# A change to a kernel

A Trainium2 kernel in raw Bass. Each change is traced through the code before it is run; then its result is given, and at the end why.

## The inputs

From the reference program:

~~~python
D_MODEL = 1024
BATCH = 1
SEQ = 512
DEPTH = 1
D_MIX = D_MODEL
ATTN_HEAD_DIM = 64
ATTN_HEADS = (D_MIX // 2) // ATTN_HEAD_DIM
ATTN_KV_HEADS = 2
ATTN_WIDTH = ATTN_HEADS * ATTN_HEAD_DIM
ATTN_KV_WIDTH = ATTN_KV_HEADS * ATTN_HEAD_DIM
WINDOW = 128
BLOCK = 128
ROPE_THETA = 10000.0
GLA_HEADS = 4
GLA_WIDTH = D_MIX - ATTN_WIDTH
GLA_DV = GLA_WIDTH // GLA_HEADS
GLA_DK = GLA_DV // 2
GLA_QK_WIDTH = GLA_HEADS * GLA_DK
GLA_GATE_RANK = 16
GLA_GATE_TAU = 16.0
GLA_CHUNK = 64
D_FF = 2816
PLE_DIM = 256
EPS = 1e-6
IN_SIZES = (ATTN_WIDTH, ATTN_KV_WIDTH, ATTN_KV_WIDTH,
            GLA_QK_WIDTH, GLA_QK_WIDTH, GLA_WIDTH, GLA_GATE_RANK, GLA_WIDTH)
D_IN = sum(IN_SIZES)
DEPTH_2 = 2
MEM_LEN = 256
BLOCK_Q = 128
CONV_W = 3
CONV_CH = D_MODEL // 2
DIFF_HEADS = 4
DIFF_HEAD_DIM = 64
DIFF_V_DIM = 2 * DIFF_HEAD_DIM
DIFF_QK = DIFF_HEADS * 2 * DIFF_HEAD_DIM
DIFF_WIDTH = DIFF_HEADS * DIFF_V_DIM
EVEN_IN = 3 * CONV_CH + 2 * DIFF_QK + DIFF_WIDTH
SB_HEADS = 16
def setup_inputs(seed=0):
    out = dict(first_inputs(seed))
    for name, value in second_inputs(seed + 1).items():
        if name != "x":
            out[name + "_2"] = value
    return out
def setup_inputs(seed=0):
    import zlib
    import numpy as np
    out = dict(_drawn_inputs(seed))
    spreads = {}
    factors = {'q_norm': 8.0,
     'k_norm': 7.386,
     'attn_sinks': 8.0,
     'ple_gate_norm': 4.704,
     'norm_xattn_2': 8.0,
     'norm_mem_2': 8.0,
     'norm_ffn_2': 3.997,
     'even_q_gain_2': 7.149,
     'even_k_gain_2': 7.4,
     'even_subln_2': 6.174,
     'x_q_gain_2': 8.0,
     'x_k_gain_2': 8.0}
    for name, (base, spread) in spreads.items():
        noise = np.random.default_rng([zlib.crc32(name.encode()), seed]).standard_normal(out[name].shape)
        drawn = base * np.exp(spread * noise) if base else spread * noise
        out[name] = __import__('jax').numpy.asarray(drawn.astype(out[name].dtype))
    for name, factor in factors.items():
        out[name] = (out[name] * factor).astype(out[name].dtype)
    return out
~~~

## The kernel

This version passes the check below. Parts that the changes do not touch are left out, as marked.

~~~python
from contextlib import ExitStack
import concourse.bass as bass
import numpy as np
from concourse import mybir
P = 128
SEQ = 512
D = 1024
KT = D // P
DFF = 2816
FT = DFF // P
EPS = 1e-6
NEG = -1e30
TILES = 16
SLAB = TILES * P
NB = SEQ // P
# ... lines 16 to 23 left out
MLP_SLABS = sum(GROUPS) + DOWN * len(GROUPS)
MIX1_SLABS = 10
MIX1_FIRST = 6
# ... lines 27 to 31 left out
AT_MIX1 = AT_MLP1 + MLP_SLABS
# ... lines 33 to 41 left out
SLABS = AT_CONV1 + MLP_SLABS
PIECES = 4
TRI = 10 * P
FAR = 3 * P
# ... lines 46 to 52 stand in the diff
CROSS_ITEMS = [(h, half) for h in range(4) for half in range(2)]
SQUARES_MIX1 = 4 + 1 + 4
SQUARES_EVEN = 4 + 4 + 4
SQUARES_CROSS = KT + KT
# ... lines 57 to 95 left out
    def done(self, sem):
        k = sem.name
        self.n[k] = self.n.get(k, 0) + 1
        self.eng.wait_ge(sem, self.i * self.per.get(k, 0) + self.n[k])
# ... lines 100 to 107 left out
def build(nc, wstream, gains, conv_w, lam_in, base, rope, later, gla_masks, alibi, gate_up,
          x_in, p_in, mem_in, out):
    ctx = ExitStack()
    with ctx:
        def sb(name, shape, dt=FP32, scope=ctx):
            return scope.enter_context(nc.sbuf_tensor(name, shape, dt))
        def sem(name):
            return ctx.enter_context(nc.semaphore(name))
# ... lines 116 to 120 left out
        op_hi = sb("op_hi", [P, KT, SEQ], FP32R)
        op_lo = sb("op_lo", [P, KT, SEQ], FP32R)
# ... lines 123 to 127 left out
        ident, ones, halves = cbase[:, 0, :], cbase[:, 1, :], cbase[:, 2, :]
# ... lines 129 to 134 left out
        sq = sb("sq", [P, 2, SEQ])
# ... lines 136 to 141 left out
        sums = sb("sums", [P, SEQ])
        tmp = sb("tmp", [P, SEQ])
        ident_r = sb("ident_r", [P, P], FP32R)
        neg_sinks = sb("neg_sinks", [P, 8])
        def gcol(name, k=0, n=1):
            return g_sb[:, GAIN[name] + k:GAIN[name] + k + n]
# ... lines 148 to 159 left out
        with ExitStack() as s:
            m1_gq = sb("m1_gq", [P, 2, SEQ], FP32, s)
            m1_gk = sb("m1_gk", [P, 2, SEQ], FP32, s)
            m1_gv = sb("m1_gv", [P, NB, SEQ], FP32, s)
            m1_gog = sb("m1_gog", [P, 4, SEQ], FP32, s)
            m1_b = sb("m1_b", [P, 2, SEQ], FP32, s)
            m1_q = sb("m1_q", [P, 4, SEQ], FP32, s)
            m1_la = sb("m1_la", [P, 2, SEQ], FP32, s)
            gl_end = sb("gl_end", [P, 2, NB], FP32, s)
            with ExitStack() as t:
                m1_gup = sb("m1_gup", [16, 2, P], FP32, t)
                m1_k = sb("m1_k", [P, SEQ], FP32, t)
                m1_band = sb("m1_band", [P, 2 * P], FP32R, t)
                m1_v = sb("m1_v", [P, NB, P], FP32, t)
# ... lines 174 to 179 stand in the diff
                gl_state = sb("gl_state", [P, NB - 1, 2, P], FP32, t)
                gl_a = sb("gl_a", [P, 2, 8, P], FP32, t)
                gl_pad = sb("gl_pad", [P, 2 * P], FP32, t)
                gl_mask = sb("gl_mask", [P, (MASKED - 1) * P // 4], FP32, t)
        with ExitStack() as s:
            pl_g = sb("pl_g", [P, 2, SEQ], FP32, s)
        with ExitStack() as s:
# ... lines 187 to 189 left out
            ev_v = sb("ev_v", [P, NB, SEQ], FP32, s)
# ... lines 191 to 212 left out
        ps = ctx.enter_context(nc.psum_tensor("ps", [P, 8, SEQ], FP32))
# ... lines 214 to 221 left out
        slab_done = sem("slab_done")
        acc_free = sem("acc_free")
# ... lines 224 to 242 left out
        rs_ready = sem("rs_ready")
        rs_used = sem("rs_used")
        v_step = sem("v_step")
# ... lines 246 to 250 left out
        pt_ready = sem("pt_ready")
        pt_copied = sem("pt_copied")
        pv_ready = sem("pv_ready")
# ... lines 254 to 261 stand in the diff
        silu_ready = sem("silu_ready")
        gl_e_ready = sem("gl_e_ready")
        gl_x_ready = sem("gl_x_ready")
        gl_kend_ready = sem("gl_kend_ready")
# ... lines 266 to 296 left out
        aux = {k: sem("landed_" + k) for k in
# ... lines 298 to 313 left out
        def acc_rows(c):
            b = pair_of(c)
            return ps[:, b:b + 2, :].rearrange("p b (r n) -> p (b r) n", r=2)
# ... lines 317 to 324 left out
        def gl_decay(l):
            return m1_la if l % 2 else sq
        def gl_turned(t, n):
# ... lines 328 to 333 stand in the diff
            return 2 * (at % 2)
        rs_emb = rs[:, 0, :]
        def emb_bank(o):
            b = pair_of(AT_EMB)
            return ps[:, [b, b + 1, 5, 6, 7][o % 5], :]
        def query_bank(job):
            return 6 + job % 2
# ... lines 341 to 357 left out
        block = ctx.enter_context(nc.Block())
        @block.sync
        def _(sp):
            sp.dma_start(g_sb[:], gains).then_inc(gains_landed, 16)
            for q in range(4):
                sp.dma_start(piece_of_slab(w_raw[:, 0, :], q), piece_of_slab(wstream[0], q)
                             ).then_inc(piece_landed[0][q], 16)
                sp.dma_start(x[:, 2 * q:2 * q + 2, :].rearrange("p k n -> p (k n)"),
                             x_in[:, 2 * q * SEQ:(2 * q + 2) * SEQ]).then_inc(x_landed[q], 16)
            for q in range(PIECES):
                sp.dma_start(piece_of_slab(w_raw[:, 1, :], q), piece_of_slab(wstream[1], q)
                             ).then_inc(piece_landed[1][q], 16)
            sp.dma_start(cbase[:].rearrange("p a b -> p (a b)"), base).then_inc(base_landed, 16)
            pairs = (SLABS - 2) // 2
            with sp.Fori(0, pairs) as i:
                for c in range(2):
                    sp.wait_ge(w_ready, 2 * i + (c + 1))
                    sp.dma_start(w_raw[:, c, :],
                                 wstream[bass.ds(2 * i + (c + 2), 1)].rearrange("a p n -> (a p) n")
                                 ).then_inc(w_landed[c], 16)
            for s in range(2 + 2 * pairs, SLABS):
                sp.wait_ge(w_ready, s - 1)
                sp.dma_start(w_raw[:, s % 2, :], wstream[s]).then_inc(w_landed[s % 2], 16)
            for d in range(DOWN - 1):
                sp.wait_ge(acc_free, SLABS - DOWN + d + 3)
                sp.dma_start(out[:, 2 * d * SEQ:(2 * d + 2) * SEQ],
                             x[:, 2 * d:2 * d + 2, :].rearrange("p k n -> p (k n)")).then_inc(out_written, 16)
            for j in range(2):
                k = KT - 2 + j
                if j:
                    sp.wait_ge(acc_free, SLABS + 2)
                else:
# ... lines 390 to 405 stand in the diff
                    if pieces and k % 2 == 0:
                        if k < KT - 2:
                            pe.wait_ge(piece_ready, (PIECES - 1) * c + k // 2 + 1)
                        else:
# ... lines 410 to 416 stand in the diff
                        mm = mm_(o, w_lo[:, c % 4, w], hi[:, k, 0:cols], start=False, stop=(k == kt - 1))
# ... lines 418 to 435 stand in the diff
                bank = JOB_BANKS[n["job"] % 2] if bank is None else bank
                for k in range(tiles):
                    pe.wait_ge(sq_ready, n["sq"] + 1)
                    mm_(ps[:, bank, 0:cols], mat, sq[:, n["sq"] % 2, 0:cols],
                        start=(k == 0), stop=(k == tiles - 1)).then_inc(sq_summed, 1)
                    n["sq"] += 1
                n["job"] += 1
            def sum_rows(cols=SEQ, columns=True):
                n["xsq"] += KT
                pe.wait_ge(xsq_used, n["xsq"])
                if n["norm"]:
                    pe.wait_ge(rs_x_ready, n["norm"])
                if n["job"]:
                    pe.wait_ge(rs_ready, n["job"])
# ... lines 450 to 456 left out
            def sum_pair():
                pe.wait_ge(rs_ready, n["job"] - 1)
                n["pair"] += 1
                pe.wait_ge(sq_added, n["pair"])
# ... lines 461 to 464 left out
            def by_halves(c, kt, half, hi=h_hi, lo=h_lo, last=False):
                start_slab(c)
                for j in range(2):
# ... lines 468 to 474 left out
                    mm.then_inc(slab_done if j else half, 1)
            def embeddings(c):
                start_slab(c)
                pe.wait_ge(p_cut, 2)
                for o in range(KT):
# ... lines 480 to 486 left out
                    mm.then_inc(emb_done if o < KT - 1 else slab_done, 1)
            def mlp(at, emb=False):
                def up(c, off=0, wait=None, pieces=False):
                    to_features(c, off, wait=wait, pieces=pieces)
                def down(c, size, off, h, emb=False):
                    for d in range(DOWN):
                        if c + d == SLABS - 1:
                            by_halves(c + d, size, half_done)
                        else:
                            to_features(c + d, off, h_hi, h_lo, size, wait=(h_ready, h) if d == 0 else None)
                        if emb and d == 0:
                            sum_rows(columns=False)
                up(at, wait=(op_ready, n["op"]), pieces=(at == 0))
# ... lines 500 to 514 left out
            def project(at, memory=False, first=0):
                for d in range(first, DOWN):
                    to_features(at + d, wait=(op_ready, n["op"]) if d == 0 else None, last=(d == DOWN - 1))
# ... lines 518 to 520 left out
            def quarter_features(c, q, halves_first=False):
# ... lines 522 to 531 left out
                if q == 3:
                    mm.then_inc(slab_done, 1)
            def eighth_features(c, e):
# ... lines 535 to 542 left out
                if e == 7:
                    mm.then_inc(slab_done, 1)
            def eighth_positions(c, e):
                if e == 0:
                    start_slab(c)
                r = e // 2
                wh = w_hi[:, c % 4, :].rearrange("p (k n) -> p k n", k=KT)
                wl = w_lo[:, c % 4, :].rearrange("p (k n) -> p k n", k=KT)
                o = acc_rows(c)[:, r, :]
                for k in range(KT // 2 * (e % 2), KT // 2 * (e % 2 + 1)):
                    xh, xl = op_hi[:, k, r * P:(r + 1) * P], op_lo[:, k, r * P:(r + 1) * P]
                    mm_(o, xh, wh[:, k, :], start=(k == 0), stop=False)
                    mm_(o, xl, wh[:, k, :], start=False, stop=False)
                    mm = mm_(o, xh, wl[:, k, :], start=False, stop=(k == KT - 1))
                if e == 7:
                    mm.then_inc(slab_done, 1)
            def attention(slabs, items, score_parts, p_blocks, outputs, turn_banks, between, scored=None):
                i0, N, T = n["it"], len(items), len(turn_banks)
                pe.wait_ge(rs_used, n["job"])
                for i in range(N + 3):
# ... lines 563 to 574 left out
                    if 2 <= i <= N + 1:
                        pe.wait_ge(p_ready, i0 + i - 1)
                        if i == 2:
                            pe.wait_ge(acc_free, slabs + 2)
                        if i - 2 >= T:
                            pe.wait_ge(pt_copied, i0 + i - 1 - T)
                        for b, src in enumerate(p_blocks(i0 + i - 2, *items[i - 2])):
                            mm = nc.tensor.transpose(ps[:, turn_banks[(i - 2) % T], b * P:(b + 1) * P], src, ident)
                        mm.then_inc(pt_ready, 1)
                    if i >= 3:
                        pe.wait_ge(pt_copied, i0 + i - 2)
# ... lines 586 to 624 stand in the diff
                lo = max(b - 1, 0) * P
                w = (b + 1) * P - lo
# ... lines 627 to 634 stand in the diff
                return [m1_s[:, it % 3, j, a * P:(a + 1) * P] for j in range(2) for a in range(2 if b else 1)]
            def slide_out(it, t, b):
                w = 2 if b else 1
                if b == 0 and t >= 1:
                    pe.wait_ge(slide_copied, t)
                for a in range(w):
                    for j in range(2):
                        mm = mm_(ps[64 * j:64 * j + 64, 3, b * P:(b + 1) * P],
                                 m1_v[:, b - w + 1 + a, 64 * j:64 * j + 64],
# ... lines 644 to 650 stand in the diff
            attention(AT_MIX1 + MIX1_FIRST, SLIDE_ITEMS, slide_scores, slide_blocks, slide_out, [2],
                      slide_between)
            pe.wait_ge(slide_copied, 4)
            pe.wait_ge(e_ready, n["it"])
            def gl_products(l, beside):
                q, k = [(m1_gq, m1_gk), (gl_q, m1_la)][l] if l <= 1 else (gl_q, gl_k)
                if l > 0:
                    pe.wait_ge(gl_qk_ready, l)
                for bp in range(2):
# ... lines 660 to 663 left out
                    elif bp:
                        pe.wait_ge(gl_s_ready, NB - 1)
# ... lines 666 to 697 left out
            pe.wait_ge(acc_free, AT_MIX1 + MIX1_SLABS + 2)
# ... lines 699 to 715 left out
            def half_features(c, upper):
# ... lines 717 to 728 left out
                if upper:
                    mm.then_inc(slab_done, 1)
# ... lines 731 to 743 left out
            to_features(AT_PLE, wait=(op_ready, n["op"]))
# ... lines 745 to 750 left out
            for d in range(4):
                to_features(c + d, wait=(op_ready, n["op"]) if d == 0 else None)
# ... lines 753 to 776 left out
            def out_tile(c, k, first=False, last=False):
# ... lines 778 to 783 left out
                if last:
                    mm.then_inc(slab_done, 1)
            def head_sum(h):
                pe.wait_ge(sq_ready, n["sq"] + 1)
# ... lines 788 to 793 left out
            def diff_scored(i):
                if i in (8, 12):
                    head_sum(i // 4 - 2)
                elif i in (10, 14):
                    pe.wait_ge(rs_ready, n["job"])
# ... lines 799 to 831 left out
            def cross(at, layer):
# ... lines 833 to 835 left out
                def project_keys(h):
                    c = at + KEY_SLABS[h]
                    if h >= 2:
                        pe.wait_ge(rs_ready, n["job"] - (h == 3))
# ... lines 840 to 854 left out
                def project_values(h, rows=(0, 1)):
# ... lines 856 to 862 left out
                    wh = w_hi[:, c % 4, :].rearrange("p (k n) -> p k n", k=KT)
                    wl = w_lo[:, c % 4, :].rearrange("p (k n) -> p k n", k=KT)
                    for r in rows:
                        o = ps[:, values, r * 256:(r + 1) * 256]
                        for k in range(KT):
                            xh, xl = cr_mhi[:, k, r * P:(r + 1) * P], cr_mlo[:, k, r * P:(r + 1) * P]
# ... lines 869 to 979 left out
            def stick_exponent(t, u):
                pe.wait_ge(softplus_cut, 3 * t + u + 1)
                for j in range(2):
                    for kb in UNITS[u]:
                        z = block_at(kb)[1]
                        for b in range(kb, NB):
                            (of, at), w = block_at(b), SEQ - b * P
                            a0 = z + (b - kb) * P
                            _, hi, lo = unit_parts(t, of)
# ... lines 989 to 1028 left out
        def _(act):
            done = Signals(act).done
            n = {"sq": 0, "job": 0, "tile": 0, "it": 0, "h": 0, "conv": 0, "summed": 0, "xsq": 0, "norm": 0,
                 "used": 0}
            f_ = nc.scalar.activation
            def high(c, off=0, half=0):
                if c >= SLABS:
                    return
                act.wait_ge(w_landed[c % 2], 16 * half + 16 * (c // 2))
                if c >= 4:
                    act.wait_ge(slab_done, off + (c - 3))
                elif c == 3:
                    act.wait_ge(slab_done, off + 1)
                f_(w_hi[:, c % 4, :], w_raw[:, c % 2, :], ACT.Copy).then_inc(w_hi_ready, 1)
            def logs_and_exps():
                nc.scalar.preload_act_table_set("natural_log_exp_and_others")
            def load(name, dst, src):
                act.dma_start(dst, src).then_inc(aux[name], 16)
            def square(src):
                if n["sq"] >= 2:
                    act.wait_ge(sq_summed, n["sq"] - 1)
                f_(sq[:, n["sq"] % 2, 0:src.shape[1]], src, ACT.Square).then_inc(sq_ready, 1)
# ... lines 1051 to 1058 left out
            def inverse_rms(size, cols=SEQ, tiles=1, bank=None, src=None):
                n["summed"] += tiles
                act.wait_ge(sq_summed, n["summed"])
                if n["job"] >= 2:
                    act.wait_ge(rs_used, n["job"] - 1)
# ... lines 1064 to 1069 left out
                f_(o, src, ACT.Ln, bias=gcol("eps"), scale=1.0 / size).then_inc(a_step, 1)
                done(a_step)
                f_(o, o, ACT.Exp, scale=-0.5).then_inc(rs_ready, 1)
                n["job"] += 1
            def square_sum(src, to=sq):
                if n["xsq"] >= 2:
                    act.wait_ge(xsq_used, n["xsq"] - 1)
                f_(to[:, n["xsq"] % 2, 0:src.shape[1]], src, ACT.Square).then_inc(xsq_ready, 1)
                n["xsq"] += 1
            def norm_x(name, at, early):
                def high_part(k):
                    f_(op_hi[:, k, :], x[:, k, :], ACT.Copy, scale=gcol(name, k)).then_inc(op_hi_ready, 1)
# ... lines 1082 to 1110 left out
            def inverse_rms_x(row=rs_x, columns=rs_col[:, 0:NB]):
                n["norm"] += 1
                act.wait_ge(sums_summed, n["norm"])
# ... lines 1114 to 1116 left out
                for dst, src in pairs:
                    f_(dst, src, ACT.Ln, bias=gcol("eps"), scale=1.0 / D).then_inc(a_step, 1)
# ... lines 1119 to 1122 left out
            def mlp(at, conv=False, emb=False):
# ... lines 1124 to 1126 left out
                def finish_up(c, f, i):
                    if conv:
                        act.wait_ge(scaled_ready, 8 * i + (n["h"] + f + 1))
                        act.wait_ge(h_ready, 8 * i + (n["h"] + f))
                        for j in range(2):
# ... lines 1132 to 1134 left out
                            f_(conv_buf[:, j, :], u_buf[:, j, :], ACT.Copy, scale=tap).then_inc(tap_ready, 1)
# ... lines 1136 to 1154 left out
                if emb:
                    high(AT_EMB + 3)
                    for o in range(KT):
                        if o < KT - 1:
                            act.wait_ge(emb_done, o + 1)
                        else:
                            act.wait_ge(slab_done, AT_EMB + 1)
                        square_sum(emb_bank(o))
                        if o < KT - 1:
                            f_(pl_e[:, o, :], emb_bank(o), ACT.Copy).then_inc(emb_kept, 1)
# ... lines 1165 to 1174 left out
            def memory_high(layer):
                act.wait_ge(aux[f"mem{layer}"], 16)
# ... lines 1177 to 1217 left out
            for q in range(PIECES):
# ... lines 1219 to 1222 left out
                for k in range(2 * q, 2 * q + 2):
                    f_(op_hi[:, k, :], x[:, k, :], ACT.Copy, scale=gcol("ffn1", k)).then_inc(op_hi_ready, 1)
# ... lines 1225 to 1228 left out
            high(2)
            act.wait_ge(base_landed, 16)
            f_(ident_r[:], ident, ACT.Copy).then_inc(ident_ready, 1)
            mlp(AT_MLP1)
            norm_x("mix", AT_MIX1, True)
            load("m1_c", m1_c[:], rope)
            load("gup", m1_gup[:], gate_up)
            c = AT_MIX1
            high(c + 3)
# ... lines 1238 to 1244 stand in the diff
                inverse_rms(64)
            high(c + 5)
            for t in range(2, 4):
                square_made(m1_q[:, t, :], c + 1)
            for t in range(2):
                inverse_rms(64)
# ... lines 1251 to 1258 stand in the diff
            done(a_step)
# ... lines 1260 to 1265 stand in the diff
            def to_start():
                f_(m1_la[:], m1_b[:], ACT.Exp)
                f_(gl_end[:], m1_b[:].rearrange("p t (b n) -> p t b n", n=P)[:, :, :, P - 1], ACT.Exp
                   ).then_inc(gl_x_ready, 1)
            def to_end(t):
                if t == 0:
                    act.wait_ge(gl_e_ready, 1)
                for b in range(NB):
                    at = slice(b * P, (b + 1) * P)
                    ins = f_(m1_la[:, t, at], m1_b[:, t, at], ACT.Exp, scale=-1.0,
# ... lines 1276 to 1292 left out
            def gl_cornered(l):
                half = 1 << (l - 1)
                for bp in range(2):
# ... lines 1296 to 1298 left out
                    for j in range(0, P, 2 * half):
                        rows = slice(j // 32 * 32, j + half)
# ... lines 1301 to 1308 left out
            act.wait_ge(acc_free, AT_MIX1 + MIX1_SLABS + 2)
# ... lines 1310 to 1337 left out
            def mixer_high(k):
                f_(op_hi[:, k, :], x[:, k, :], ACT.Copy, scale=gcol("mix0", k)).then_inc(op_hi_ready, 1)
# ... lines 1340 to 1364 left out
            act.wait_ge(aux["bias"], 16)
# ... lines 1366 to 1446 left out
            act.wait_ge(aux["taps0"], 16)
# ... lines 1448 to 1450 left out
            for d in range(12):
# ... lines 1452 to 1454 left out
                elif d == 6:
                    act.wait_ge(aux["od_mask"], 16)
                    f_(od_later[:], od_mask[:], ACT.Copy).then_inc(later_ready, 1)
            def soft(t, u):
                buf, _, _ = unit_parts(t, u)
# ... lines 1460 to 1467 left out
            act.wait_ge(slab_done, AT_ODD + ODD_SLABS)
# ... lines 1469 to 1488 left out
        def _(dve):
# ... lines 1490 to 1504 left out
                ins = v.scalar_tensor_tensor(dst, src, gain, rs[:, n["job"] % 2, 0:cols], ALU.mult, ALU.mult)
# ... lines 1506 to 1550 left out
            def rs_rows(rows, n_cols, c0=0):
                return rs_col[:, c0:c0 + rows].unsqueeze(2).to_broadcast([P, rows, n_cols])
            def head_norm(tiles, gains_, cols=SEQ):
                for i, (tile, g) in enumerate(zip(tiles, gains_)):
                    apply(tile, tile, g, cols, last=(i == len(tiles) - 1))
# ... lines 1556 to 1566 left out
            def keep(c, dsts, scale=None):
                dve.wait_ge(slab_done, c + 1)
                for j, dst in enumerate(dsts):
                    rows = dst.shape[0]
                    if scale is None:
                        ins = v.tensor_tensor(dst, acc(c, j)[0:rows, :], rs_x[0:rows, :], ALU.mult)
                    else:
                        ins = v.scalar_tensor_tensor(dst, acc(c, j), scale, rs_x[:], ALU.mult, ALU.mult)
                    if j == len(dsts) - 1:
                        ins.then_inc(acc_free, 1)
                        done(acc_free)
                    else:
                        ins.then_inc(v_step, 1)
                        done(v_step)
            def keep_rows(c, dst, cols=256):
                dve.wait_ge(slab_done, c + 1)
                v.tensor_tensor(dst, acc_rows(c)[:, :, 0:cols], rs_rows(NB, cols), ALU.mult).then_inc(acc_free, 1)
                done(acc_free)
            def low(c, off=0):
                if c >= SLABS:
                    return
                dve.wait_ge(w_hi_ready, off + (c + 1))
                v.tensor_tensor(w_lo[:, c % 4, :], w_raw[:, c % 2, :], w_hi[:, c % 4, :].bitcast(FP32),
                                ALU.subtract).then_inc(w_ready, 1)
            def update_and_norm(c, name, scale=1.0, early=False, first=0, beside=None):
# ... lines 1592 to 1599 left out
                if name is None:
                    for j in range(2):
                        k = KT - 2 + j
                        if j:
                            dve.wait_ge(slab_done, SLABS)
# ... lines 1605 to 1610 left out
            def mlp(at, name, conv=False, scale=0.5, emb=False):
                def up(c, f, i):
                    dve.wait_ge(slab_done, 12 * i + (c + 1))
# ... lines 1614 to 1630 left out
                    else:
                        v.tensor_tensor(sil[:, c % 2, :], acc(c, 0), rs_x[:], ALU.mult).then_inc(scaled_ready, 1)
                        done(scaled_ready)
                        v.tensor_tensor(tmp[:], acc(c, 1), rs_x[:], ALU.mult).then_inc(acc_free, 1)
# ... lines 1635 to 1637 left out
                    v.tensor_tensor(tmp[:], sil[:, c % 2, :], value, ALU.mult).then_inc(v_step, 1)
                    done(v_step)
                    slot = f % 8
                    v.tensor_copy(h_hi[:, slot, :], tmp[:]).then_inc(v_step, 1)
# ... lines 1642 to 1673 left out
                update_and_norm(at + 24 + GROUPS[2] + emb, name, scale, early=True,
                                beside=beside_down if emb else None)
# ... lines 1676 to 1755 left out
            for q in range(PIECES):
                low_piece(1, q)
            mlp(AT_MLP1, "mix")
            c = AT_MIX1
# ... lines 1760 to 1773 stand in the diff
            low(c + 3)
            keep(c + 1, [m1_q[:, 2, :], m1_q[:, 3, :]])
# ... lines 1776 to 1813 stand in the diff
                    dve.wait_ge(pv_ready, it + 1)
                    v.tensor_copy(m1_q[:, t, :], ps[:, 3, :]).then_inc(slide_copied, 1)
                    done(slide_copied)
            b_flat = m1_b[:].rearrange("p a n -> p (a n)")
            e_flat = m1_la[:].rearrange("p a n -> p (a n)")
# ... lines 1819 to 1828 left out
            def running_sums(t):
                for b in range(NB):
                    at = slice(b * P, (b + 1) * P)
                    v.tensor_tensor_scan(m1_b[:, t, at], ones, m1_la[:, t, at], 0.0, ALU.mult, ALU.add
                                         ).then_inc(v_step, 1)
                    done(v_step)
            def from_start():
                dve.wait_ge(gl_x_ready, 1)
                v.tensor_tensor(rs[:], m1_gq[:], m1_la[:], ALU.mult).then_inc(gl_e_ready, 1)
# ... lines 1838 to 1847 left out
            def from_end():
                dve.wait_ge(gl_x_ready, 2)
                v.tensor_tensor(k_to_end(), m1_gk[:], m1_la[:], ALU.mult).then_inc(gl_kend_ready, 1)
# ... lines 1851 to 1857 stand in the diff
                a, b, to = (0, size, m1_la) if l == 1 else (half, half, gl_k)
                dve.wait_ge(gl_x_ready, l + 2)
                if l > 1:
                    dve.wait_ge(gl_p_ready, 2 * l)
                v.tensor_tensor(parts(gl_q)[:, :, a:size], parts(m1_gq)[:, :, a:size],
                                parts(gl_decay(l))[:, :, a:size], ALU.mult).then_inc(v_step, 1)
                done(v_step)
                v.tensor_tensor(parts(to)[:, :, 0:b], parts(m1_gk)[:, :, 0:b], parts(gl_decay(l))[:, :, 0:b],
                                ALU.mult).then_inc(gl_qk_ready, 1)
                done(gl_qk_ready)
            attention(len(SLIDE_ITEMS),
# ... lines 1869 to 1875 stand in the diff
                for bp in range(2):
                    dve.wait_ge(gl_p_ready, 2 * l + bp + 1)
                    if l == 0:
                        ins = v.tensor_tensor(gl_a[:, bp, :, :], gl_raw(bp), spread(ident, 8), ALU.mult)
# ... lines 1880 to 1900 left out
            dve.wait_ge(aux["gl_mask"], 16)
# ... lines 1902 to 1915 left out
            for h in range(4):
                apply(tmp[:], ps[:, h, :], gcol("gla_out"))
                v.tensor_tensor(tmp[:], tmp[:], m1_gog[:, h, :], ALU.mult).then_inc(v_step, 1)
# ... lines 1919 to 1922 left out
            dve.wait_ge(aux["p"], 16)
# ... lines 1924 to 1939 left out
            def gate(k):
# ... lines 1941 to 1943 left out
                else:
                    dve.wait_ge(slab_done, c + 1)
# ... lines 1946 to 1948 left out
            def onto_x_gated(k):
                dve.wait_ge(gated, k + 1)
                v.tensor_tensor(tmp[:], pl_g[:, k % 2, :], pl_e[:, k, :], ALU.mult).then_inc(v_step, 1)
                done(v_step)
                v.tensor_tensor(x[:, k, :], x[:, k, :], tmp[:], ALU.add).then_inc(gated_x, 1)
# ... lines 1954 to 1979 left out
            def convolve(d):
                c = AT_EVEN + EVEN_FIRST
                dve.wait_ge(slab_done, c + d + 1)
# ... lines 1983 to 2000 left out
            def out_gate(d):
                c = AT_EVEN + EVEN_FIRST
                dve.wait_ge(slab_done, c + 4 + d + 1)
# ... lines 2004 to 2024 left out
            dve.wait_ge(aux["lam"], 16)
# ... lines 2026 to 2038 left out
            v.tensor_scalar(stat[:, 35:36], gcol("subln"), 1.0 - LAM0, None, ALU.mult).then_inc(v_step, 1)
# ... lines 2040 to 2058 left out
            def head_operands():
                dve.wait_ge(slab_done, AT_EVEN + EVEN_SLABS)
# ... lines 2061 to 2081 left out
            def cross(at, layer):
                def keep_keys(h):
                    c = at + KEY_SLABS[h]
                    dve.wait_ge(slab_done, c + 1)
# ... lines 2086 to 2088 left out
                def keep_values(h):
                    c = at + VALUE_SLABS[h]
                    dve.wait_ge(slab_done, c + 1)
                    v.tensor_tensor(cr_v[:, :, h * 256:(h + 1) * 256],
                                    ps[:, 2 - keys_bank(at), :].rearrange("p (a n) -> p a n", a=2),
                                    rs_rows(2, 256, NB), ALU.mult).then_inc(acc_free, 1)
                    done(acc_free)
# ... lines 2096 to 2165 left out
            dve.wait_ge(aux["taps0"], 16)
# ... lines 2167 to 2175 left out
            def softplus(t, u):
                buf, hi, lo = unit_parts(t, u)
# ... lines 2178 to 2180 left out
                v.tensor_copy(hi, buf).then_inc(v_step, 1)
                done(v_step)
                v.tensor_tensor(lo, buf, hi.bitcast(FP32), ALU.subtract).then_inc(softplus_cut, 1)
# ... lines 2184 to 2210 left out
            dve.wait_ge(aux["taps1"], 16)
            mlp(AT_CONV1, None, True, 1.0)
def _tiles(w, columns):
    kt = w.shape[0] // P
    out = []
    for c in columns:
        t = np.zeros((w.shape[0], P), w.dtype)
        t[:, :c.shape[1]] = c
        out.append(t.reshape(kt, P, P).transpose(1, 0, 2))
    return out
def _pair(a, b):
    s = np.zeros((P, SLAB), a.dtype)
    flat = np.concatenate([a.reshape(P, -1), b.reshape(P, -1)], axis=1)
    s[:, :flat.shape[1]] = flat
    return s
def _features(w):
    t = _tiles(w, [w[:, i:i + P] for i in range(0, w.shape[1], P)])
    if len(t) % 2:
        t.append(np.zeros_like(t[0]))
    return [_pair(t[i], t[i + 1]) for i in range(0, len(t), 2)]
def _positions(w):
    pad = -w.shape[1] % 256
    if pad:
        w = np.concatenate([w, np.zeros((w.shape[0], pad), w.dtype)], axis=1)
    return [w[:, i:i + 256].reshape(KT, P, 256).transpose(1, 0, 2).reshape(P, SLAB)
            for i in range(0, w.shape[1], 256)]
def _mlp(up_a, up_b, down):
# ... lines 2238 to 2240 left out
    for size in GROUPS:
        out += [_pair(a[f + i], b[f + i]) for i in range(size)]
        rows = down[f * P:(f + size) * P]
        out += _features(rows)
        f += size
    return out
def _by_partition(v):
    return np.asarray(v).reshape(-1, P).T
def _shape_constants():
    f = np.float32
    i, j = np.arange(P)[:, None], np.arange(P)[None, :]
# ... lines 2252 to 2264 stand in the diff
        size, half = 1 << l, 1 << (l - 1)
        gla.append((i // size == j // size) & (i % size < half) & (j % size >= half))
    gla = np.concatenate(gla, axis=1).astype(np.uint8).view(f)
    dist = np.arange(P)[:, None] + (NB - 1) * P - np.arange(SEQ)[None, :]
    slopes = 2.0 ** (-8.0 * np.arange(1, 5) / 4)
    alibi = np.concatenate([np.where(dist >= 0, -8 * s * dist, NEG) for s in slopes], axis=1).astype(f)
    return base, rope, later, gla, alibi
def lay_out(i):
    w_in = i["w_in"][0]
    aq, ak, av, gq, gk, gv, glr, gog = np.split(w_in, np.cumsum([512, 128, 128, 256, 256, 512, 16])[:7], axis=1)
    order = [h for t in range(4) for h in (t, t + 4)]
# ... lines 2276 to 2285 stand in the diff
    slabs += ffn2[:-DOWN] + [np.concatenate([t.reshape(P, 2 * P) for t in pt], axis=1)] + ffn2[-DOWN:]
    slabs += _features(i["ple_w_gate"][0])
    ew = i["even_w_in_2"][0]
    slabs += _features(ew[:, 1536:2560]) + _positions(ew[:, 2560:3072])
    for t in range(4):
        slabs += _features(np.concatenate([ew[:, 512 + t * P:512 + (t + 1) * P],
                                           ew[:, 1024 + t * P:1024 + (t + 1) * P]], axis=1))
    slabs += _features(ew[:, 0:512])
    slabs += _features(i["even_w_out_2"][0])
# ... lines 2295 to 2297 left out
        for where, of in ((KEY_SLABS, _features(kv[:, :D])), (VALUE_SLABS, _positions(kv[:, D:])),
                          (QUERY_SLABS, _features(i["x_w_q_2"][l]))):
# ... lines 2300 to 2312 left out
    cols = {
# ... lines 2314 to 2331 left out
    base, rope, later, gla, alibi = _shape_constants()
    turned = lambda a: np.ascontiguousarray(a.reshape(a.shape[0], -1, P).transpose(2, 1, 0)).reshape(P, -1)
# ... lines 2334 to 2355 left out
~~~

## The check

Each version is built for the chip and then run in the instruction-level simulator with its race detector on. The run must end, and the outputs must be finite and agree with the reference within bounds. A version can fail by a data race, a semaphore race, a deadlock, NaN or inf, wrong values, a read of memory that it has not written, or a refusal by the build. The simulator fills memory that was never written with NaN and refuses most reads of bytes that still belong to an earlier tile. The race detector takes semaphore waits and drains, with what follows from them, as order. Queue order serves between TensorE's matmuls and transposes, except in the row-tile case below; on another engine it does not order a compute instruction's write after an earlier compute instruction's read, whatever the distance. It also counts as data races, when nothing orders them, two engines on one PSUM bank and 32-partition quadrant, reads included; two matmuls from different row tiles of one tiling mode into one bank and quadrant; and two Pool instructions in which different Q7 cores both read or both write the same 16 partitions, the cores being counted from each operand's start partition. A wait on an engine's compute instruction covers its earlier compute instructions. Most reads of SBUF or PSUM bytes last written under another tensor's name are refused, padding included.

## Change 1, to the kernel above

~~~diff
--- before.py
+++ after.py
@@ -46,7 +46,8 @@
 UNITS = [(3, 2), (1,), (0,)]
 UNIT_COLUMNS = [FAR, 3 * P, 4 * P]
 UNIT_AT = [0, FAR, FAR + 3 * P]
-M1C = 2 * SEQ + P + 2 * P
+M1C = 2 * SEQ + 2 * P
+RANK = 16
 LAM0 = 0.8 - 0.6
 SLIDE_ITEMS = [(t, b) for t in range(4) for b in range(NB)]
 DIFF_ITEMS = [(h, b) for h in range(4) for b in range(NB)]
@@ -174,6 +175,7 @@
                 m1_s = sb("m1_s", [P, 3, 2, 2 * P], FP32, t)
                 m1_pt = sb("m1_pt", [P, 2, 4 * P], FP32, t)
                 m1_c = sb("m1_c", [P, M1C], FP32, t)
+                m1_glr = sb("m1_glr", [P, NB, RANK], FP32, t)
             with ExitStack() as t:
                 gl_q = sb("gl_q", [P, 2, SEQ], FP32, t)
                 gl_k = sb("gl_k", [P, 2, SEQ], FP32, t)
@@ -254,8 +256,11 @@
         ident_ready = sem("ident_ready")
         band_ready = sem("band_ready")
         slide_copied = sem("slide_copied")
-        rot_ready = sem("rot_ready")
+        rot_ready = [sem(f"rot_ready{t}") for t in range(5)]
         rot_read = sem("rot_read")
+        glr_ready = sem("glr_ready")
+        glr_turned = sem("glr_turned")
+        glr_kept = sem("glr_kept")
         gate_ready = sem("gate_ready")
         z_ready = sem("z_ready")
         soft_ready = sem("soft_ready")
@@ -328,6 +333,10 @@
             return gl_k[:, t, n]
         def gl_raw(bp):
             return ps[:, 4 + 2 * bp:6 + 2 * bp, :].rearrange("p c (a n) -> p (c a) n", n=P)
+        def swapped(t):
+            return m1_s[:, t % 3, :, :].rearrange("p a n -> p (a n)")
+        def rotated_tile(t):
+            return m1_q[:, t, :] if t < 4 else m1_k[:]
         def k_to_end():
             return m1_c[:, 0:2 * SEQ].rearrange("p (t n) -> p t n", t=2)
         def keys_bank(at):
@@ -390,16 +399,25 @@
                     sp.wait_ge(half_kept, 1)
                 sp.dma_start(out[:, k * SEQ:(k + 1) * SEQ], x[:, k, :]).then_inc(out_written, 16)
             sp.wait_ge(out_written, 16 * (DOWN + 1))
+        @block.gpsimd
+        def _(pool):
+            for t in range(5):
+                pool.wait_ge(rs_used, t + 1)
+                if t >= 3:
+                    pool.wait_ge(rot_read, t - 2)
+                for a in range(4):
+                    to, of = slice(32 * a, 32 * a + 32), slice(32 * (a ^ 1), 32 * (a ^ 1) + 32)
+                    pool.dma_start(swapped(t)[to, :], rotated_tile(t)[of, :]).then_inc(rot_ready[t], 16)
         @block.tensor
         def _(pe):
-            n = {"op": 0, "h": 0, "sq": 0, "job": 0, "rot": 0, "it": 0, "xsq": 0, "norm": 0, "pair": 0}
+            n = {"op": 0, "h": 0, "sq": 0, "job": 0, "it": 0, "xsq": 0, "norm": 0, "pair": 0}
             mm_ = nc.tensor.matmul
             def start_slab(c, off=0):
                 pe.wait_ge(w_ready, off + (c + 1))
                 same = pair_of(c) == pair_of(c - 1)
                 pe.wait_ge(acc_free, off + (c + (2 if same else 1)))
             def to_features(c, off=0, hi=op_hi, lo=op_lo, kt=KT, cols=SEQ, wait=None, last=False,
-                            pieces=False):
+                            pieces=False, js=(0, 1)):
                 if not pieces:
                     start_slab(c, off)
                 for k in range(kt):
@@ -410,7 +428,7 @@
                             start_slab(c)
                     if wait is not None:
                         pe.wait_ge(wait[0], wait[1] + (k + 1))
-                    for j in range(2):
+                    for j in js:
                         o, w = acc(c, j)[:, 0:cols], slice((j * kt + k) * P, (j * kt + k + 1) * P)
                         mm_(o, w_hi[:, c % 4, w], hi[:, k, 0:cols], start=(k == 0), stop=False)
                         mm_(o, w_hi[:, c % 4, w], lo[:, k, 0:cols], start=False, stop=False)
@@ -418,18 +436,21 @@
                     if last and k < kt - 1:
                         mm.then_inc(op_used, 1)
                 mm.then_inc(slab_done, 1)
-            def to_positions(c, hi=op_hi, lo=op_lo, rows=SEQ):
+            def to_positions(c, cols=256, beside={}):
                 start_slab(c)
                 wh = w_hi[:, c % 4, :].rearrange("p (k n) -> p k n", k=KT)
                 wl = w_lo[:, c % 4, :].rearrange("p (k n) -> p k n", k=KT)
-                for r in range(rows // P):
-                    o = acc_rows(c)[:, r, :]
+                for r in range(NB):
+                    o = acc_rows(c)[:, r, 0:cols]
                     for k in range(KT):
-                        xh, xl = hi[:, k, r * P:(r + 1) * P], lo[:, k, r * P:(r + 1) * P]
-                        mm_(o, xh, wh[:, k, :], start=(k == 0), stop=False)
-                        mm_(o, xl, wh[:, k, :], start=False, stop=False)
-                        mm = mm_(o, xh, wl[:, k, :], start=False, stop=(k == KT - 1))
-                mm.then_inc(slab_done, 1)
+                        xh, xl = op_hi[:, k, r * P:(r + 1) * P], op_lo[:, k, r * P:(r + 1) * P]
+                        mm_(o, xh, wh[:, k, 0:cols], start=(k == 0), stop=False)
+                        mm_(o, xl, wh[:, k, 0:cols], start=False, stop=False)
+                        mm = mm_(o, xh, wl[:, k, 0:cols], start=False, stop=(k == KT - 1))
+                    if r == NB - 1:
+                        mm.then_inc(slab_done, 1)
+                    if r in beside:
+                        beside[r]()
             def sum_squares(tiles, mat=ones, cols=SEQ, bank=None):
                 if n["job"] >= 2:
                     pe.wait_ge(rs_ready, n["job"] - 1)
@@ -586,39 +607,29 @@
                         outputs(i0 + i - 3, *items[i - 3])
                 n["it"] += N
             mlp(AT_MLP1)
-            def rotate(tile, job):
-                pe.wait_ge(rs_used, job + 1)
-                if n["rot"] >= 2:
-                    pe.wait_ge(rot_read, n["rot"] - 1)
-                mm_(ps[:, 5 + n["rot"] % 2, :], m1_c[:, 2 * SEQ:2 * SEQ + P], tile, start=True, stop=True).then_inc(rot_ready, 1)
-                n["rot"] += 1
             c = AT_MIX1
             to_features(c, wait=(op_ready, n["op"]))
             sum_rows()
             to_features(c + 1)
-            job = n["job"]
             for t in range(2):
                 sum_squares(1, halves)
-            to_features(c + 2)
-            pe.wait_ge(aux["m1_c"], 16)
-            for t in range(2):
-                rotate(m1_q[:, t, :], job + t)
+            to_features(c + 2, js=(0,))
             for t in range(2):
                 sum_squares(1, halves)
-            to_positions(c + 3)
-            for t in range(2, 4):
-                rotate(m1_q[:, t, :], job + t)
+            to_positions(c + 3, P + RANK)
             sum_squares(1, halves)
-            to_features(c + 4)
-            rotate(m1_k[:], job + 4)
-            pe.wait_ge(aux["gup"], 16)
-            pe.wait_ge(acc_free, c + 2 + 3)
-            pe.wait_ge(rot_read, 4)
-            for t in range(2):
-                if t:
-                    pe.wait_ge(rs_ready, n["job"])
-                mm = mm_(ps[:, 6 + t, :], m1_gup[:, t, :], sums[0:16, :], start=True, stop=True)
-            mm.then_inc(gate_ready, 1)
+            def turn_ranks():
+                pe.wait_ge(glr_ready, 1)
+                for b in range(NB):
+                    mm = nc.tensor.transpose(ps[0:RANK, 6, b * P:(b + 1) * P], m1_glr[:, b, :], ident)
+                mm.then_inc(glr_turned, 1)
+            def gates():
+                pe.wait_ge(aux["gup"], 16)
+                pe.wait_ge(glr_kept, 1)
+                for t in range(2):
+                    mm = mm_(ps[:, 5 + t, :], m1_gup[:, t, :], sums[0:RANK, :], start=True, stop=True)
+                mm.then_inc(gate_ready, 1)
+            to_positions(c + 4, beside={0: turn_ranks, 2: gates})
             to_features(c + 5)
             n["op"] += KT
             def slide_scores(i, t, b):
@@ -627,8 +638,8 @@
                 return [(ps[:, 4 + 2 * (i % 2) + j, 0:w], m1_q[64 * j:64 * j + 64, t, b * P:(b + 1) * P],
                          m1_k[64 * j:64 * j + 64, lo:(b + 1) * P], m1_band[:, 2 * P - w:2 * P]) for j in range(2)]
             def slide_between(i):
-                if i < len(SLIDE_ITEMS):
-                    eighth_positions(AT_MIX1 + MIX1_FIRST + i // 8, i % 8)
+                if i // 8 == 1:
+                    eighth_positions(AT_MIX1 + MIX1_FIRST + 1, i % 8)
                 else:
                     eighth_features(AT_MIX1 + MIX1_FIRST + i // 8, i % 8)
             def slide_blocks(it, t, b):
@@ -644,7 +655,6 @@
                                  m1_pt[:, it % 2, (j * w + a) * P:(j * w + a + 1) * P],
                                  start=(a == 0), stop=(a == w - 1))
                 mm.then_inc(pv_ready, 1)
-            pe.wait_ge(rot_read, n["rot"])
             pe.wait_ge(z_ready, 2)
             pe.wait_ge(ident_ready, 1)
             pe.wait_ge(band_ready, 1)
@@ -1238,7 +1248,7 @@
             inverse_rms_x()
             high(c + 4)
             act.wait_ge(aux["m1_c"], 16)
-            f_(m1_band[:], m1_c[:, 2 * SEQ + P:M1C], ACT.Copy).then_inc(band_ready, 1)
+            f_(m1_band[:], m1_c[:, 2 * SEQ:M1C], ACT.Copy).then_inc(band_ready, 1)
             for t in range(2):
                 square_made(m1_q[:, t, :], c)
             for t in range(2):
@@ -1251,8 +1261,9 @@
             high(c + 6)
             square_made(m1_k[:], c + 2)
             inverse_rms(64)
+            act.wait_ge(glr_turned, 1)
+            f_(sums[0:RANK, :], ps[0:RANK, 6, :], ACT.Copy).then_inc(glr_kept, 1)
             high(c + 7)
-            high(c + 8)
             act.wait_ge(z_ready, 2)
             sp = sq[:].rearrange("p a n -> p (a n)")
             f_(sp, m1_la[:].rearrange("p a n -> p (a n)"), ACT.Abs).then_inc(a_step, 1)
@@ -1260,6 +1271,7 @@
             f_(sp, sp, ACT.Exp, scale=-1.0).then_inc(a_step, 1)
             done(a_step)
             f_(sp, sp, ACT.Ln, bias=1.0).then_inc(soft_ready, 1)
+            high(c + 8)
             def slide_exps(it, i):
                 t, b = SLIDE_ITEMS[i]
                 exponentials(it, m1_s, 2 * P if b else P, sinks=2 * t)
@@ -1760,14 +1772,13 @@
             low(c + 2)
             use_rs_x()
             cos, sin = m1_c[:, 0:SEQ], m1_c[:, SEQ:2 * SEQ]
-            def rotated(tile):
-                dve.wait_ge(rot_ready, n["rot"] + 1)
-                v.tensor_tensor(tmp[:], ps[:, 5 + n["rot"] % 2, :], sin, ALU.mult).then_inc(rot_read, 1)
+            def rotated(t):
+                tile = rotated_tile(t)
+                dve.wait_ge(rot_ready[t], 64)
+                v.tensor_tensor(tmp[:], swapped(t), sin, ALU.mult).then_inc(rot_read, 1)
                 done(rot_read)
                 v.tensor_tensor(tile, tile, cos, ALU.mult).then_inc(v_step, 1)
                 done(v_step)
-                n["rot"] += 1
-                dve.wait_ge(rot_read, n["rot"])
                 v.tensor_tensor(tile, tile, tmp[:], ALU.add).then_inc(v_step, 1)
                 done(v_step)
             keep(c, [m1_q[:, 0, :], m1_q[:, 1, :]])
@@ -1776,38 +1787,44 @@
             low(c + 4)
             for t in range(2):
                 head_norm([m1_q[:, t, :]], [gcol("q")])
-            keep(c + 2, [m1_k[:], sums[0:16, :]])
+            keep(c + 2, [m1_k[:]])
             low(c + 5)
+            for t in range(2, 4):
+                head_norm([m1_q[:, t, :]], [gcol("q")])
             dve.wait_ge(aux["m1_c"], 16)
             for t in range(2):
-                rotated(m1_q[:, t, :])
-            for t in range(2, 4):
-                head_norm([m1_q[:, t, :]], [gcol("q")])
+                rotated(t)
             dve.wait_ge(slab_done, c + 4)
-            v.tensor_tensor(m1_v[:], acc_rows(c + 3)[:, :, 0:P], rs_rows(NB, P), ALU.mult).then_inc(v_step, 1)
-            done(v_step)
-            v.tensor_tensor(m1_gv[:, :, 0:P], acc_rows(c + 3)[:, :, P:2 * P], rs_rows(NB, P),
+            v.tensor_tensor(m1_glr[:], acc_rows(c + 3)[:, :, P:P + RANK], rs_rows(NB, RANK), ALU.mult
+                            ).then_inc(glr_ready, 1)
+            done(glr_ready)
+            v.tensor_tensor(m1_gv[:, :, 3 * P:4 * P], acc_rows(c + 3)[:, :, 0:P], rs_rows(NB, P),
                             ALU.mult).then_inc(acc_free, 1)
             done(acc_free)
-            for t in range(2, 4):
-                rotated(m1_q[:, t, :])
+            rotated(2)
+            head_norm([m1_k[:]], [gcol("k")])
+            rotated(3)
             low(c + 6)
-            head_norm([m1_k[:]], [gcol("k")])
-            keep(c + 4, [m1_gq[:, 0, :], m1_gq[:, 1, :]], scale=64 ** -0.5)
-            rotated(m1_k[:])
-            low(c + 7)
+            rotated(4)
             dve.wait_ge(gate_ready, 1)
             for t in range(2):
-                v.tensor_scalar(m1_la[:, t, :], ps[:, 6 + t, :], gcol("gate_b", t), None,
+                v.tensor_scalar(m1_la[:, t, :], ps[:, 5 + t, :], gcol("gate_b", t), None,
                                 ALU.add).then_inc(z_ready, 1)
                 done(z_ready)
+            dve.wait_ge(slab_done, c + 5)
+            v.tensor_tensor(m1_v[:], acc_rows(c + 4)[:, :, 0:P], rs_rows(NB, P), ALU.mult).then_inc(v_step, 1)
+            done(v_step)
+            v.tensor_tensor(m1_gv[:, :, 0:P], acc_rows(c + 4)[:, :, P:2 * P], rs_rows(NB, P),
+                            ALU.mult).then_inc(acc_free, 1)
+            done(acc_free)
+            low(c + 7)
             v.tensor_scalar(neg_sinks[:], gcol("sinks", 0, 8), -1.0, None, ALU.mult).then_inc(v_step, 1)
             done(v_step)
             def keep_values(k):
                 if k == 0:
-                    keep_rows(c + 6, m1_gv[:, :, P:3 * P])
+                    keep(c + 6, [m1_gk[:, 0, :], m1_gk[:, 1, :]])
                 else:
-                    keep_rows(c + 7, m1_gv[:, :, 3 * P:4 * P], cols=P)
+                    keep_rows(c + 7, m1_gv[:, :, P:3 * P])
             def slide_out(it, i):
                 t, b = SLIDE_ITEMS[i]
                 if b == NB - 1:
@@ -1851,7 +1868,7 @@
                 done(gl_kend_ready)
             log_decays()
             running_sums(0)
-            keep(c + 5, [m1_gk[:, 0, :], m1_gk[:, 1, :]])
+            running_sums(1)
             def gl_scaled(l):
                 half, size = 1 << (l - 1), 1 << l
                 parts = lambda t: flat(t).rearrange("p (a n) -> p a n", n=size)
@@ -1869,7 +1886,7 @@
                       lambda it, i: maxima(it, 2 * P if SLIDE_ITEMS[i][1] else P, 2 * SLIDE_ITEMS[i][0]),
                       lambda it, i: probabilities(it, m1_s, 2 * P if SLIDE_ITEMS[i][1] else P, sinks=True),
                       slide_out, c, None, {},
-                      {0: lambda: running_sums(1), 4: from_start, 5: lambda: low(c + 8), 7: lambda: keep_values(0),
+                      {0: lambda: keep(c + 5, [m1_gq[:, 0, :], m1_gq[:, 1, :]], scale=64 ** -0.5), 4: from_start, 5: lambda: low(c + 8), 7: lambda: keep_values(0),
                        9: from_end, 10: lambda: gl_decays(1), 12: lambda: low(c + 9), 15: lambda: keep_values(1),
                        16: lambda: low(c + 10), 17: lambda: low(c + 11), 18: lambda: gl_scaled(1)}, outs_first=True)
             def gl_masked(l):
@@ -2252,13 +2269,11 @@
     base = np.concatenate([i == j, np.ones((P, P)), (i // 64) == (j // 64)], axis=1).astype(f)
     inv = (f(10000.0) ** (-np.arange(0, 64, 2, dtype=f) / f(64))).astype(f)
     ang = (np.arange(SEQ, dtype=f)[None, :] * np.tile(inv, 4)[:, None]).astype(f)
-    turn = np.zeros((P, P), f)
-    for m in range(P):
-        turn[m + 32 if m % 64 < 32 else m - 32, m] = -1.0 if m % 64 < 32 else 1.0
+    turned = np.sin(ang) * np.where(i % 64 < 32, -1.0, 1.0)
     q, k = np.arange(P)[:, None], np.arange(2 * P)[None, :]
     rel = k - P - q
     band = np.where((rel <= 0) & (rel > -P), 0.0, NEG)
-    rope = np.concatenate([np.cos(ang), np.sin(ang), turn, band], axis=1).astype(f)
+    rope = np.concatenate([np.cos(ang), turned, band], axis=1).astype(f)
     later = np.concatenate([-1.0 * (i >= j), -np.ones((P, P)), np.where(j > i, 0.0, NEG)], axis=1).astype(f)
     gla = []
     for l in range(1, MASKED):
@@ -2276,10 +2291,10 @@
     aq = aq.reshape(D, 8, 64)[:, order].reshape(D, 512)
     w_out = i["w_out"][0]
     w_out = np.concatenate([w_out[:512].reshape(8, 64, D)[order].reshape(512, D), w_out[512:]])
-    kg = _tiles(w_in, [ak, glr])
     slabs = _mlp(i["ffn1_w_gate"][0], i["ffn1_w_up"][0], i["ffn1_w_down"][0])
-    slabs += _features(aq) + [_pair(kg[0], kg[1])] + _positions(np.concatenate([av, gv[:, :P]], axis=1))
-    slabs += _features(gq) + _features(gk) + _positions(gv[:, P:]) + _features(gog) + _features(w_out)
+    slabs += _features(aq) + _features(ak) + _positions(np.concatenate([gv[:, 3 * P:], glr], axis=1))
+    slabs += _positions(np.concatenate([av, gv[:, :P]], axis=1)) + _features(gq) + _features(gk)
+    slabs += _positions(gv[:, P:3 * P]) + _features(gog) + _features(w_out)
     proj = i["ple_w_proj"][0]
     pt = _tiles(proj, [proj[:, k:k + P] for k in range(0, D, P)])
     ffn2 = _mlp(i["ffn2_w_gate"][0], i["ffn2_w_up"][0], i["ffn2_w_down"][0])
~~~

### Trace

1. Hunks in order.
- Constants: `M1C` drops the 128 turn columns to 1280; `RANK = 16`.
- SBUF: `m1_glr` [128,4,16], after `m1_c`.
- Semaphores: `rot_ready` becomes five; `glr_ready`, `glr_turned`, `glr_kept` are new.
- Helpers: `swapped(t)` is slot t%3 of `m1_s`; `rotated_tile(t)`.
- A gpsimd block: 20 SBUF-to-SBUF DMAs swap 32-row blocks.
- PE helpers: `js` in `to_features`; `cols` and `beside` in `to_positions`.
- PE mixer: rotations leave; `turn_ranks` writes bank 6, `gates` banks 5 and 6; slab roles change; c+6 becomes features; a `rot_read` wait goes.
- ACT: band slice, a copy into `sums[0:16]`, `high(c + 8)` later.
- DVE: rotation, keeps and running sums reordered.
- Host: signed sine, no turn matrix, new slab order.

2. Rotation arithmetic. The old matrix gave -tile[m+32] for m%64<32, and tile[m-32] otherwise. The new copy puts block `a ^ 1` into block a, so row m receives row m^32, and `turned` carries the sign. `rope` is 512+512+256 = 1280 wide, equal to `M1C`; band starts at `2 * SEQ` in both places. The product is the same.

3. Are the DMA's source bytes final? `pool.wait_ge(rs_used, t + 1)` counts head norms. Their DVE order is q0, q1, q2, q3, k, matching t = 0..4. The base of zero agrees with `SQUARES_MIX1 = 4 + 1 + 4`, and the preceding mlp's norm is counted under "norm". DVE next writes the tile in `rotated(t)`, only after `dve.wait_ge(rot_ready[t], 64)`. Four DMAs of 16 make 64, so only complete landing satisfies it. The Trainium skill's DMA page warns about sharing a semaphore among DMAs in flight, but that danger is a partial threshold; 64 is the full total and the semaphore is used for one t only.

4. Slots of `m1_s`: t=0,1,2 use 0,1,2; t=3 uses 0 after `rot_read` 1, and t=4 uses 1 after `rot_read` 2. `rot_read` is attached to the DVE read of `swapped(t)`, so the overwrite follows the right read. The slot view is 2*256 = 512 contiguous columns, fully written by four 32-row blocks before use. Later attention writes to `m1_s` come after PE's `z_ready` wait, which covers `rotated(4)` on DVE. That same wait covers the rotated q and k, replacing the removed `rot_read` wait.

5. Does Pool block the chain? DVE runs q0, q1 norms, keep c+2, `low(c + 5)`, q2, q3 norms, then rotations 0 and 1. Pool has `rs_used` up to 4 by then. `rotated(2)` needs `rs_used` 3, already met. The k norm gives 5; `rotated(3)` needs `rot_read` 1 and `rotated(4)` needs 2. No wait points forward.

6. New slab c+3: gv's last 128 columns and 16 rank columns are padded to 256, and PE uses the first 144. `acc_rows(c + 3)[:, :, P:P + RANK]` and `0:P` are both written. Two row blocks share a bank, but each accumulation finishes before the next start. DVE takes ranks first, then gv, whose `acc_free` frees the pair. c+2 is one tile plus a zero tile; `js=(0,)` writes bank j=0 and `keep(c + 2, [m1_k[:]])` reads only that bank, incrementing once.

7. Ring among PE, DVE and ACT. PE does row block 0 of c+4 and waits `glr_ready` 1. DVE reaches that after slab_done c+4 (slab c+3), already issued by PE. Its rs_ready inputs are jobs 0 to 3, issued earlier. PE then transposes and signals `glr_turned`. ACT waits there after `inverse_rms` of k, which needs job 4's sums, issued by PE before c+4, and `rs_used` 3, given by q2's norm. ACT copies and signals `glr_kept`; PE runs `gates` after row block 2; DVE takes `gate_ready` after `low(c + 6)`, whose `high(c + 6)` stands before ACT's new wait. `low(c + 7)` follows z and `high(c + 7)` precedes ACT's z wait. The ring closes without a cycle.

8. The ranks themselves. Each transpose takes `m1_glr[:, b, :]` [128,16] with a 128-square identity to [16,128] at columns b*128; 16 output partitions are within quadrant 0. The ACT copy is PSUM to SBUF at 16 partitions. `gates` contracts 16 ranks with 512 positions, as before. `rs_rows` has already applied the per-position norm. `sums` is overwritten only after PE's earlier reads, through `glr_turned`; DVE may reuse it after `gate_ready`.

9. Could bank 5 or 6 collide? The old rotations already occupied both between jobs, while DVE read them, so the old rotations interleaved with the job sums without conflict; the `JOB_BANKS` line itself is left out. Transposes in 6 precede `glr_turned`, ACT's read precedes `glr_kept`, then gates write 5 and 6. DVE reads after `gate_ready`, and scores enter banks 4 and 5 only after `z_ready` 2. The K=16 gates and the K=64 score at row 64 in bank 5 are separated by that same wait.

10. Attention accumulators. c+5 is kept at DVE beside 0, later than before. PE needs c+5 free at `acc_free, slabs + 2` when i == 2. Its slab finished before attention, so DVE's keep does not need PE's later work. c+6 needs c+4 free, done before attention. At i=0..7 PE makes c+6 by features, kept as gk at 7; at i=8..15 c+7 by positions, kept as gv[P:3P] at 15. gq precedes `from_start` at 4; gk precedes `from_end` at 9. `running_sums(1)` is merely earlier.

11. `high(c + 8)` after `soft_ready`: it needs slab c+4 done and `low(c + 6)`, both met; `low(c + 8)` waits at 5. No later ACT increment is required by what it waits for.

12. Space and aliases: the first inner scope falls by 512 bytes and gains 256. `gl_mask` starts at byte 20480, over the old turn matrix and now over band columns. Band's only read is ACT's early copy, finished before `band_ready` and so before attention. The line that issues the mask load is left out.

13. Host order: 2 + 1 + 1 + 1 + 2 (gq, gk) + 1 + 2 = 10 slabs, equal to `MIX1_SLABS`. gv parts 0:P, P:3P and 3P:4P land in their own columns. Other callers of `to_positions` are left out; the printed call shape `to_positions(c)` still fits.

14. No fault stands. The riskiest access is the Pool DMA into a reused `m1_s` slot, closed by `pool.wait_ge(rot_read, t - 2)` and by the wait for 64. The forecast is a pass, with residual doubt in the unseen bank table and mask load.

Verdict before the run: it passes the check (chance of passing: 83 in 100).

### Result

The version passed the check. It also gave the right result on a Trainium2 chip.

## Why change 1 passed

A near version failed with a semaphore race:

~~~text
SemaphoreRace: DVE (I-14327) waits for semaphore $154 rot_ready >= 64, which can be met by Pool (I-109) (incremented it to 16), Pool (I-110) (incremented it to 32), Pool (I-111) (incremented it to 48), Pool (I-112) (incremented it to 64) and also by Pool (I-117) (incremented it to 128), Pool (I-119) (incremented it to 144), Pool (I-120) (incremented it to 160), Pool (I-121) (incremented it to 176): on hardware the wait may pass after either.
~~~

From that version to this one:

~~~diff
--- before.py
+++ after.py
@@ -257,5 +257,5 @@
         band_ready = sem("band_ready")
         slide_copied = sem("slide_copied")
-        rot_ready = sem("rot_ready")
+        rot_ready = [sem(f"rot_ready{t}") for t in range(5)]
         rot_read = sem("rot_read")
         glr_ready = sem("glr_ready")
@@ -408,5 +408,5 @@
                 for a in range(4):
                     to, of = slice(32 * a, 32 * a + 32), slice(32 * (a ^ 1), 32 * (a ^ 1) + 32)
-                    pool.dma_start(swapped(t)[to, :], rotated_tile(t)[of, :]).then_inc(rot_ready, 16)
+                    pool.dma_start(swapped(t)[to, :], rotated_tile(t)[of, :]).then_inc(rot_ready[t], 16)
         @block.tensor
         def _(pe):
@@ -1775,5 +1775,5 @@
             def rotated(t):
                 tile = rotated_tile(t)
-                dve.wait_ge(rot_ready, 64 * (t + 1))
+                dve.wait_ge(rot_ready[t], 64)
                 v.tensor_tensor(tmp[:], swapped(t), sin, ALU.mult).then_inc(rot_read, 1)
                 done(rot_read)
~~~

The easiest break is the completion count of the Pool copies. `rotated(0)` comes after all four q norms, and for t < 3 Pool waits only on `rs_used`. The copies for t = 0, 1 and 2 can therefore be in flight together before DVE has read anything.

The near version put all of them on one semaphore and waited `64 * (t + 1)`. Its message shows this: DVE's wait for 64 can be met by I-109 to I-112, but also by I-117, I-119, I-120 and I-121. The message does not say which t those later instructions serve; they are likely copies for t = 1 and 2.

The rule comes from the message and from the Trainium skill's DMA page. DMAs finish independently, so a partial total on a semaphore shared by DMAs in flight does not say whose bytes landed. Early increments of t = 1 could fill the 64 while part of `swapped(0)` is unwritten.

`then_inc(rot_ready[t], 16)` with `dve.wait_ge(rot_ready[t], 64)` prevents it. Exactly four DMAs touch each semaphore, and 4 × 16 = 64 is its final value, so only all four can meet the wait. Slot reuse is held separately by `pool.wait_ge(rot_read, t - 2)`. This version passed the check and was right on the chip; the near version on a chip is not run.

The trace in hindsight. Step 3 decided it: "64 is the full total and the semaphore is used for one t only" is the distinction on which the near version failed. Step 4 closed reuse of the three slots.



Step 9 relied on the old rotations for banks 5 and 6, because the `JOB_BANKS` line is left out. Step 10's statement that c+6 needs c+4 free rests on the body of `pair_of`, also left out. Step 12 left the mask load open and step 13 the other callers of `to_positions`. The check's pass settles these doubts for the simulator; the correct chip result covers only the run made there.

To carry over. When a change replaces a matmul with several DMAs per item, and items can be in flight together, check that each wait asks for the full total of a semaphore that only that item's DMAs increment, or that every increment it does not count is ordered after the wait or after the increments it counts.
